# A change to a kernel

A Trainium2 kernel in Tile. Each change is traced through the code before it is run; then its result is given, and at the end why.

## The inputs

From the reference program:

~~~python
D_MODEL = 1024
BATCH = 1
SEQ = 512
DEPTH = 1
N_HEADS_A = 8
HEAD_DIM = 64
N_KV_GROUPS = 2
Q_PER_GROUP = N_HEADS_A // N_KV_GROUPS
D_ATTN = N_HEADS_A * HEAD_DIM
D_KV = N_KV_GROUPS * HEAD_DIM
CMP_BLOCK = 32
CMP_STRIDE = 16
CMP_HIDDEN = 256
SLC_BLOCK = 64
N_SELECT = 16
N_LOCAL = 2
WINDOW = 512
Q_CHUNK = 128
ATTN_SCALE = HEAD_DIM ** -0.5
NEG = -1e30
FORCE_SCORE = 1e4
D_RNN = D_MODEL
N_RNN_BLOCKS = 16
RNN_BLOCK = D_RNN // N_RNN_BLOCKS
CONV_WIDTH = 4
LRU_C = 8.0
D_FF = 4 * D_MODEL
EPS = 1e-6
IN_SIZES = (D_ATTN, D_KV, D_KV, D_KV, D_KV, D_KV, D_KV, N_HEADS_A * 3, D_RNN, D_RNN, D_MODEL, D_MODEL)
IN_SPLITS = tuple(int(v) for v in np.cumsum(IN_SIZES)[:-1])
D_IN = int(sum(IN_SIZES))
kernel_name = "hybrid_nsa_rglru_gated_block"
~~~

The reference program's inputs, by name, type and shape:

~~~text
x: float32 [1, 512, 1024]
norm1_w: float32 [1, 1024]
w_in: float32 [1, 1024, 5400]
cmp_pos_k: float32 [1, 32, 64]
cmp_pos_v: float32 [1, 32, 64]
cmp_k_w1: float32 [1, 2048, 256]
cmp_k_w2: float32 [1, 256, 64]
cmp_v_w1: float32 [1, 2048, 256]
cmp_v_w2: float32 [1, 256, 64]
conv_w: float32 [1, 4, 1024]
conv_b: float32 [1, 1024]
lru_w_a: float32 [1, 16, 64, 64]
lru_b_a: float32 [1, 1024]
lru_w_i: float32 [1, 16, 64, 64]
lru_b_i: float32 [1, 1024]
lru_lambda: float32 [1, 1024]
w_up_attn: float32 [1, 512, 1024]
w_up_rnn: float32 [1, 1024, 1024]
w_out: float32 [1, 1024, 1024]
norm2_w: float32 [1, 1024]
mlp_w1: float32 [1, 1024, 4096]
mlp_w2: float32 [1, 4096, 1024]
final_norm_w: float32 [1024]
~~~

## The kernel

This version passes the check below. Parts that the changes do not touch are left out, as marked.

~~~python
from contextlib import ExitStack
import concourse.bass as bass
import concourse.tile as tile
from concourse import mybir
from concourse._compat import with_exitstack
F32 = mybir.dt.float32
F32R = mybir.dt.float32r
BF16 = mybir.dt.bfloat16
NW = 10
AF = mybir.ActivationFunctionType
OP = mybir.AluOpType
AX = mybir.AxisListType
P = 128
S = 512
D = 1024
KD = D // P
NH = 8
NG = 2
DH = 64
NT = S // P
NCB = 32
EPS = 1e-6
ASC = DH ** -0.5
NEG = -1e30
FT = 32
CDF = 1
NTMP = 13
NWARM = 10
DMA_AHEAD = 5
CONV_AHEAD = 2
AV_LAG = 2
PORD = (1, 5, 6, 2, 7, 4, 3)
PLAST = (1, 5, 6, 2, 7, 4, 3)
SDVE = (15, 103)
PW = (1, 5, 6, 2, 7, 4, 3)
UORD = (0, 4, 1, 5, 2, 6, 3, 7)
WLO = "dd" * 14
HSEQ = "0PP1PP2PP3P"
TD = 2
QL = 6
YPOOL = (0,)
ML = 6
HLO = "dd"
ELO = "dd" * 7
LLO = "dd" * 14
PARTS = 2
MID = "kvgccccSTgcccc"
EAHEAD = (0, 0)
HPT = "mm"
HQD = 4
KPD = 3
XSTEP = 2
XN = 3
SCT = "av"
CDEL = 0
GSTEP = (2,) * 16
VEC = {}
_o = 0
for _n, _w in (("n1", 8), ("n2", 8), ("cw", 32), ("cb", 8), ("ba", 8), ("bi", 8), ("lam", 8)):
    VEC[_n] = (_o, _o + _w)
    _o += _w
NVEC = _o
RORDER = [(0, 0)] + [x for c in range(1, 8) for x in ((0, c), (1, c - 1))] + [(1, 7)]
@with_exitstack
def kernel_body(ctx: ExitStack, tc: tile.TileContext, a, out: bass.AP):
    nc = tc.nc
    pe, act, dve, pool, sp = nc.tensor, nc.scalar, nc.vector, nc.gpsimd, nc.sync
    const = ctx.enter_context(tc.tile_pool(name="const", bufs=1))
    ring = ctx.enter_context(tc.tile_pool(name="ring", bufs=1))
    wpool = ctx.enter_context(tc.tile_pool(name="wpool", bufs=3))
    tmp = ctx.enter_context(tc.tile_pool(name="tmp", bufs=NTMP))
    small = ctx.enter_context(tc.tile_pool(name="small", bufs=4))
    psum = ctx.enter_context(tc.tile_pool(name="psum", bufs=2, space=bass.MemoryType.PSUM))
    ctx.enter_context(tc.manual_schedule(engines={nc.tensor.engine, nc.sync.engine}))
    early = tc.manual_schedule(engines={pe.engine, sp.engine, act.engine, dve.engine, pool.engine})
    early.__enter__()
    def f(x):
        return x.bitcast(F32)
    RING = {"X": 16, "A": 8, "B": 8, "R": 16, "T": 8}
    def rt(tag, name, dt=F32):
        return ring.tile([P, S], dt, name=name, tag=tag, bufs=RING[tag])
    def tt(name, shape=None, dt=F32):
        return tmp.tile(shape or [P, S], dt, name=name, tag="tmp")
    def wt(name, dt=F32R):
        return wpool.tile([P, 1024], dt, name=name, tag="w", bufs=NW)
    def pt(tag, name, shape=None):
        return psum.tile(shape or [P, S], F32, name=name, tag=tag)
    def st(name, shape):
        return small.tile(shape, F32, name=name)
    warm = const.tile([P, S], BF16, name="warm")
    dve.memset(warm, 0.0)
    tiny = const.tile([P, 1], F32, name="tiny")
    dve.memset(tiny, 0.0)
    act.activation(tiny, tiny, AF.Exp)
    wps = pt("av", "warm_ps")
    for _ in range(NWARM):
        pe.matmul(wps, lhsT=warm[:, 0:P], rhs=warm, start=True, stop=True)
    vec = const.tile([P, NVEC], F32, name="vec")
    sp.dma_start(vec, a["vec"])
    def v(n, c, k=1):
        o = VEC[n][0] + c * k
        return vec[:, o:o + k]
    jobs = []
    hw = set()
    def job(src, n=1024, lo="dd", hi="aa", by="sw"):
        if by == "hw":
            hw.add(len(jobs))
        jobs.append((src, n, lo + hi))
    for t in range(4):
        job(None)
    job(a["wz"][0], by="hw")
    job(a["wz"][1], by="hw")
    VK = ((0, 3), (3, 6), (6, 8))
    for k0, k1 in VK:
        job(a["wv"][:, k0 * 280:k1 * 280], (k1 - k0) * 280, by="hw")
    job(a["wz"][2])
    job(a["wz"][3])
    for t in range(20, 36):
        job(a["wz"][t])
    tail = [a["wz"][4 + 2 * c + kind] for kind, c in RORDER] + [a["wua"][n] for n in range(4)]
    for w in tail:
        job(w)
    for j in UORD:
        job(a["wur"][j])
    WHEAD = len(jobs)
    for n, p in enumerate(PW):
        for u in range(2):
            jobs.append((("w", p, u), 1024, WLO[4 * n + 2 * u:][:2] + "aa"))
    CH = [[2 * n, 2 * n + 1] for n in range(6)] + [[12, 13, 14, 15]]
    NC = len(CH)
    CH = dict(enumerate(CH), w=[100, 101, 102, 103])
# ... lines 132 to 137 left out
    LHEAD = len(jobs) + len(units) - 14
# ... lines 139 to 145 left out
    raws, convs = {}, {}
    nxt = {"dma": 0, "conv": 0, "use": 0}
    def load(n):
        src, w, _ = jobs[n]
        if n in hw:
            raws[n] = const.tile([P, 1024], F32, name="vraw", tag="big", bufs=2) if n > 5 else wt("wraw", F32)
            sp.dma_start(raws[n][:, :w], src)
        else:
            raws[n] = wt("whi")
            pool.dma_start(raws[n][:, :w], src)
    def conv(n):
        src, w, _ = jobs[n]
        if n in hw:
            hi, lo = wt("whi"), wt("wlo")
            q = w // 2
            for m in range(2):
                sl = slice(m * q, (m + 1) * q)
                act.copy(hi[:, sl], raws[n][:, sl])
                pump(1, lambda sl=sl: dve.tensor_tensor(
                    lo[:, sl], raws[n][:, sl], f(hi[:, sl]), op=OP.subtract))
            pump(0)
        else:
            hi, lo = raws[n], wt("wlo")
            act.activation(lo[:, :w], f(hi[:, :w]), AF.Copy, scale=-1.0)
            pool.dma_start(lo[:, :w], src, accum_op=OP.add)
        convs[n] = (hi, lo)
        done.add(n)
    done = set()
    def dma_to(i):
        while nxt["dma"] <= min(i, len(jobs) - 1):
            n = nxt["dma"]
            src, w, _ = jobs[n]
            if n >= 4 and not isinstance(src, tuple):
                if n not in raws:
                    load(n)
                nxt["dma"] += 1
                continue
            if isinstance(src, tuple):
                if src[0] == NC - 1 and PLAST.index(src[1]) == 2 and nxt["use"] <= LHEAD:
                    break
                if src[0] == "w" and PW.index(src[1]) == 2 and nxt["use"] <= WHEAD:
                    break
                p_dma(*src)
                nxt["dma"] += 1
                continue
# ... lines 191 to 198 left out
            nxt["dma"] += 1
    def split(hi, lo, src, eng="d", he="a"):
        if he == "a":
            act.copy(hi, src)
        else:
            dve.tensor_copy(hi, src)
        (pool if eng == "p" else dve).tensor_tensor(lo, src, f(hi), op=OP.subtract)
    def conv_to(i, parts=1):
        while nxt["conv"] <= min(i, len(jobs) - 1):
            n = nxt["conv"]
            src, w, eng = jobs[n]
            dma_to(n)
            if not isinstance(src, tuple):
                if n not in done:
                    conv(n)
            else:
                hi = wt("whi")
                lo = wt("wlo")
                q = -(-w // (2 * parts)) * 2
                for m in range(parts):
                    sl = slice(m * q, min(w, (m + 1) * q))
                    if isinstance(jobs[n][0], tuple):
                        fn = lambda hi=hi, lo=lo, sl=sl, n=n, eng=eng, m=m: p_conv(jobs[n][0], m, hi[:, sl], lo[:, sl], eng[m])
                    else:
                        fn = lambda hi=hi, lo=lo, sl=sl, n=n, eng=eng, m=m: split(hi[:, sl], lo[:, sl], raws[n][:, sl], eng[m % 2], eng[2 + m % 2])
                    if m == 0:
                        fn()
                    else:
                        defer(m, fn)
                convs[n] = (hi, lo)
            nxt["conv"] += 1
    RPOS = {0: [(0, 0)], 1: [(0, 1)], 2: [(1, 1)], 3: [(1, 0)]}
    RW = {0: [(0, 0)], 1: [(0, 1)], 2: [(1, 1), (1, 0)]}
    if PW[1] == 2:
        RW = {0: [(0, 0)], 1: [(1, 0)], 2: [(0, 1), (1, 1)]}
    RLAST = {0: [(0, 0)], 1: [(0, 1)], 2: [(1, 1), (1, 0)]}
    BUSE = {1: (0, 0), 5: (0, 0), 6: (0, 0), 7: (0, 1), 2: (1, 0), 4: (0, 0), 3: (1, 1)}
    PREP = {5: ((0, 0), (0, 1), (0, 0)), 6: ((0, 0), (1, 1), (0, 0)), 7: ((0, 1), (1, 1), (0, 1)),
            4: ((0, 0), (1, 0), (0, 0))}
    AFTER = {1: (5,), 5: (6, 7), 6: (4,)}
    braw = {}
    def p_dma(n, prod, u):
# ... lines 241 to 243 left out
        if n == "w":
            if pos == 2 and u == 0:
                for x, y in RW[2][::-1] if RW[2][0] == (1, 1) else RW[2]:
                    for pr in CH[n]:
# ... lines 248 to 256 left out
        for x, y in (RLAST if last else RPOS).get(pos, ()):
            for pr in prs:
                r = rt("R" if last and x else "B", f"braw{pr}_{x}{y}")
                sp.dma_start(r, a["w2"][pr * 2 + x, y])
                braw[pr, x, y] = r
    def p_conv(key, m, hi, lo, eng):
        n, prod, u = key
        pr = CH[n][2 * u + m]
        split(hi, lo, braw[(pr,) + BUSE[prod]], eng)
        for nx in AFTER.get(prod, ()):
            o, i0, i1 = (braw[(pr,) + k] for k in PREP[nx])
            pool.tensor_tensor(o, i0, i1, op=OP.subtract)
    def wnext():
        i = nxt["use"]
        nxt["use"] += 1
        if ahead[0]:
            conv_to(i)
            dma_to(i + ahead[0])
            conv_to(i + ahead[1], PARTS)
        return convs.pop(i) if i in convs else raws[i]
    lanes = []
    late = []
    def pump(n, fn=None):
        if fn:
            late.append(fn)
        while len(late) > n:
            late.pop(0)()
# ... lines 284 to 287 left out
    def defer(n, fn):
        deferred.append((slot[0] + n, fn))
    def tick():
        slot[0] += 1
        due = [x for x in deferred if x[0] <= slot[0]]
        deferred[:] = [x for x in deferred if x[0] > slot[0]]
        for _, fn in due:
            fn()
        for ln in list(lanes):
            if next(ln, "end") == "end":
                lanes.remove(ln)
    def drain():
        while lanes or deferred:
            tick()
# ... lines 302 to 304 left out
    for i in range(NT):
        for c in range(2):
            xq[i, c] = tt(f"xq{i}{c}")
            sp.dma_start(xq[i, c], a["xt"][i, c])
    posr = const.tile([P, 2, 16], F32, name="posr")
    sp.dma_start(posr, a["pos"])
    craw = []
    def c_load():
        t = const.tile([P, 1024], F32, name=f"craw{len(craw)}", tag="big", bufs=2)
        sp.dma_start(t, a["cw1"][len(craw)])
        craw.append(t)
    ones = const.tile([P, P], F32, name="ones")
    dve.memset(ones, 1.0)
    ident = const.tile([P, P], F32, name="ident")
    pool.affine_select(ident, ones, pattern=[[-1, P]], compare_op=OP.is_equal, fill=0.0,
                       base=0, channel_multiplier=1)
    mhalf = const.tile([P, NT], F32, name="mhalf")
    dve.memset(mhalf, -0.5)
    def ss_pow(ps, nt, name, r):
        ms = st(name + "_ms", [P, nt])
        dve.tensor_tensor(ms, ps[:, :, 0], ps[:, :, 1], op=OP.add)
        dve.tensor_scalar(ms, ms, 1.0 / D, EPS, op0=OP.mult, op1=OP.add)
        pool.tensor_tensor(r, ms, mhalf[:, :nt], op=OP.pow)
        return r
    def ss_bcast(r, nt, name):
        pb = pt("av", name + "_b", [P, nt * P])
        for i in range(nt):
            pe.matmul(pb[:, i * P:(i + 1) * P], lhsT=r[:, i:i + 1].to_broadcast([P, P]), rhs=ident,
                      start=(i == 0), stop=True, skip_group_check=True)
        return pb
    o1 = tt("o1", [P, NT, NCB])
    pool.memset(o1, 1.0)
    m01 = const.tile([P, NT, NCB], F32, name="m01")
    pool.affine_select(m01, o1, pattern=[[P, NT], [-16, NCB]], compare_op=OP.is_ge, fill=0.0,
                       base=-31, channel_multiplier=1)
    mneg = const.tile([P, NT, NCB], F32, name="mneg")
    tri = const.tile([P, P], BF16, name="tri")
    pool.affine_select(tri, warm[:, 0:P], pattern=[[-1, P]], compare_op=OP.is_ge, fill=NEG,
                       base=0, channel_multiplier=1)
    identb = const.tile([P, P], BF16, name="identb")
    uc = const.tile([P, 8], F32, name="uc")
    ac = const.tile([P, 8], F32, name="ac")
    hb = const.tile([P, 16], F32, name="hb")
# ... lines 348 to 373 left out
    sel = const.tile([P, DH], F32, name="sel")
    pool.tensor_tensor(sel, ident[:, 0:DH], ident[:, DH:P], op=OP.add)
    consts = constants()
    ssq1 = const.tile([P, NT, 2], F32, name="ssq1")
    qps = [pt("mm", "q0"), pt("mm", "q1"), pt("s", "q2"), pt("s", "q3")]
    rb = const.tile([P, S], F32, name="rb")
    xwh, xwl, wq = [], [], []
    for k in range(KD):
        if k % 2 == 0:
# ... lines 383 to 385 left out
            nxt["use"] += 1
            nxt["conv"] += 1
        hs = slice((k % 2) * S, (k % 2 + 1) * S)
        xh = rt("R", f"xwh{k}", F32R)
        xl = rt("R", f"xwl{k}", F32R)
        act.copy(wh2[:, hs], raw[:, hs])
        act.activation(xh, xT[k], AF.Identity, scale=v("n1", k))
        dve.tensor_tensor(wl2[:, hs], raw[:, hs], f(wh2[:, hs]), op=OP.subtract)
        dve.scalar_tensor_tensor(xl, xT[k], v("n1", k), f(xh), op0=OP.mult, op1=OP.subtract)
        xwh.append(xh)
        xwl.append(xl)
        wq.append((wh2[:, hs], wl2[:, hs]))
        next(consts, None)
    for i in range(NT):
        for c in range(2):
            act.activation(xq[i, c], xq[i, c], AF.Square, accum_out=ssq1[:, i, c:c + 1])
    rc = const.tile([P, NT], F32, name="rc")
    rch = const.tile([P, NT], F32, name="rch")
    for k in range(KD):
        for t in range(3):
            for j in range(4):
                cs = slice(j * P, (j + 1) * P)
                l_, r_ = ((wq[k][0], xwh[k]), (wq[k][1], xwh[k]), (wq[k][0], xwl[k]))[t]
                pe.matmul(qps[j], lhsT=l_[:, cs], rhs=r_, start=(k == 0 and t == 0),
                          stop=(k == KD - 1 and t == 2))
        if k == 5:
            conv(4)
            rs_ = ss_pow(ssq1, NT, "n1", rc)
            dve.tensor_scalar(rch, rc, 0.5, None, op0=OP.mult)
        if k == 5:
            conv(5)
        if k == 6:
            rb_ps = ss_bcast(rs_, NT, "n1")
            act.copy(rb, rb_ps)
            conv(6)
            conv(7)
            load(9)
            load(8)
            c_load()
        if k == 1:
            load(4)
            load(5)
            load(6)
            load(7)
    nxt["use"], nxt["conv"] = 4, max(4, nxt["conv"])
    xnh, xnl = [], []
    for k in range(KD):
        xnh.append(rt("X", f"xnh{k}", F32R))
        xnl.append(rt("X", f"xnl{k}", F32R))
    def xn_part(k0, k1):
        for k in range(k0, k1):
            x32 = tt("x32")
            dve.scalar_tensor_tensor(x32, xT[k], v("n1", k), rb, op0=OP.mult, op1=OP.mult)
            act.copy(xnh[k], x32)
            pump(1, lambda k=k, x32=x32: dve.tensor_tensor(xnl[k], x32, f(xnh[k]), op=OP.subtract))
    qs = [rt("A", f"qs{h}", F32R) for h in range(NH)]
    def q_evac(j):
        q32 = tt("q32")
        dve.tensor_tensor(q32, qps[j], rb, op=OP.mult)
        e, o = qs[2 * j], qs[2 * j + 1]
        act.copy(e[0:64], q32[0:64])
        act.copy(o[64:128], q32[64:128])
        def lo():
            dve.tensor_tensor(e[64:128], q32[0:64], f(e[0:64]), op=OP.subtract)
            dve.tensor_tensor(o[0:64], q32[64:128], f(o[64:128]), op=OP.subtract)
        pump(1, lo)
    def unit_mm(ps, w, ah, al, ks, first=True, last=True, sl=slice(0, S), o=0, ticks=True):
        wh, wl = w
        n = len(ks)
        for i, k in enumerate(ks):
            c = slice(o + i * P, o + (i + 1) * P)
            pe.matmul(ps, lhsT=wh[:, c], rhs=ah[k][:, sl], start=(first and i == 0), stop=False)
            pe.matmul(ps, lhsT=wl[:, c], rhs=ah[k][:, sl], start=False, stop=False)
            pe.matmul(ps, lhsT=wh[:, c], rhs=al[k][:, sl], start=False, stop=(last and i == n - 1))
            if ticks and i % step[0] == step[0] - 1 and i < n - 1:
                tick()
    def full_unit(ah, al, name, evac, tag="mm"):
        w = wnext()
        ps = pt(tag, name)
        unit_mm(ps, w, ah, al, range(KD))
        evac(ps)
        tick()
    def z_unit(name, evac, tag="mm"):
        full_unit(xnh, xnl, name, evac, tag)
    def xw_unit(name, evac, tag):
        full_unit(xwh, xwl, name, evac, tag)
    kh, kl = {}, {}
    def k_evac(ps, br):
        k32 = tt("k32")
        dve.tensor_tensor(k32, ps, rb, op=OP.mult)
        for g in range(NG):
            rs, ro = slice(g * 64, g * 64 + 64), slice(64 - g * 64, 128 - g * 64)
            h = rt("B", f"kh{br}{g}", F32R)
            l = rt("B", f"kl{br}{g}", F32R)
            act.copy(h[rs], k32[rs])
            kh[br, g], kl[br, g] = h, l
        def lo():
            for g in range(NG):
                rs, ro = slice(g * 64, g * 64 + 64), slice(64 - g * 64, 128 - g * 64)
                h, l = kh[br, g], kl[br, g]
                dve.tensor_tensor(l[rs], k32[rs], f(h[rs]), op=OP.subtract)
                act.copy(h[ro], k32[rs])
                act.copy(l[ro], f(l[rs]))
        pump(1, lo)
    for j in range(4):
        q_evac(j)
    conv(9)
    load(10)
    xn_part(0, 3)
    conv(10)
    xw_unit("k0", lambda ps: k_evac(ps, 0), "t")
    conv(8)
    c_load()
    load(11)
    xn_part(3, 8)
    conv(11)
    pump(0)
    xw_unit("k1", lambda ps: k_evac(ps, 1), "t")
    vs = [const.tile([P, 2, NG, P], F32R, name=f"vs{i}", tag="vs", bufs=NT) for i in range(NT)]
    gt = const.tile([P, NT, 24], F32, name="gt")
    vps = [pt("mm", "v0"), pt("mm", "v1"), pt("s", "v2"), pt("s", "v3")]
    for k0, k1 in VK:
        wh, wl = wnext()
        for k in range(k0, k1):
            ws = slice((k - k0) * 280, (k - k0 + 1) * 280)
            for i in range(NT):
                isl = slice(i * P, (i + 1) * P)
                o_ = vps[i][:, :280]
                pe.matmul(o_, lhsT=xwh[k][:, isl], rhs=wh[:, ws], start=(k == 0), stop=False)
                pe.matmul(o_, lhsT=xwh[k][:, isl], rhs=wl[:, ws], start=False, stop=False)
                pe.matmul(o_, lhsT=xwl[k][:, isl], rhs=wh[:, ws], start=False, stop=(k == KD - 1))
        tick()
    for i in (2, 3, 0, 1):
        pv = vps[i][:, 0:256].rearrange("p (b g d) -> p b g d", b=2, g=NG)
        act.activation(vs[i][:, :, :, 0:64], pv, AF.Copy, scale=rc[:, i:i + 1])
        act.activation(gt[:, i, :], vps[i][:, 256:280], AF.Tanh, scale=rch[:, i:i + 1])
        for b in range(2):
            dve.scalar_tensor_tensor(vs[i][:, b, :, 64:128], pv[:, b], rc[:, i:i + 1], f(vs[i][:, b, :, 0:64]),
                                     op0=OP.mult, op1=OP.subtract)
        dve.tensor_scalar(gt[:, i, :], gt[:, i, :], 0.5, 0.5, op0=OP.mult, op1=OP.add)
    cw2k = const.tile([P, 2, P], F32, name="cw2k")
    sp.dma_start(cw2k, a["cw2k"])
    cw2v = const.tile([P, 2, DH], F32, name="cw2v")
    sp.dma_start(cw2v, a["cw2v"])
    kcd = const.tile([P, NG, 2, NCB], F32R, name="kcd")
    vcs = const.tile([2 * NCB, NG, P], F32R, name="vcs")
    ready = {}
    def gelu_t(x, t):
        act.activation(t, x, AF.Square)
        dve.tensor_scalar(t, t, 0.044715, 1.0, op0=OP.mult, op1=OP.add)
        dve.tensor_tensor(t, t, x, op=OP.mult)
        act.activation(t, t, AF.Tanh, scale=0.7978845608028654)
    def big(name, shape, dt=F32):
        return const.tile(shape, dt, name=name, tag="big", bufs=2)
    tc_ = {}
    tg_ = {}
    def t_evac(ps, w):
        for c in range(4):
            t = ring.tile([P, 4, 2, DH], F32R, name=f"tc{c}", tag="T", bufs=8)
            tv = t.rearrange("p j l (g n) -> p l g j n", g=NG)
            for g in range(NG):
                act.copy(tv[:, 0, g, :, NCB - 1], posr[:, w, c * 4:c * 4 + 4])
                dve.tensor_tensor(tv[:, 1, g, :, NCB - 1], posr[:, w, c * 4:c * 4 + 4],
                                  f(tv[:, 0, g, :, NCB - 1]), op=OP.subtract)
            tc_[w, c] = t
            tg_[w, c] = tv
        def part(c):
            m, s0 = c // 2, (c % 2) * 8
            for g in range(NG):
                pv = ps[g * 64:g * 64 + 64].rearrange("p (n s) -> p n s", s=16)
                for hf in range(2):
                    hs = slice(hf * 64, hf * 64 + 64)
                    src = pv[:, m:m + NCB - 1, s0 + hf:s0 + hf + 7:2]
                    h, l = (tg_[w, c][hs, x, g, :, 0:NCB - 1].rearrange("p j n -> p n j") for x in range(2))
                    act.copy(h, src)
                    pump(2, lambda l=l, h=h, src=src: dve.tensor_tensor(l, src, f(h), op=OP.subtract))
        for c in range(4):
            part(c)
    def cmp_finish(hp, w):
        hs = tt("hs", [P, 2 * P])
        act.copy(hs, hp)
        for _ in range(HQD):
            yield
        hq = pt("t", "hq", [P, 2, NG, NCB])
        for hf in range(2):
            pe.matmul(hq[:, hf].rearrange("p g n -> p (g n)"), lhsT=hs[:, hf * P:hf * P + P], rhs=sel,
                      start=(hf == 0), stop=True, skip_group_check=True)
        hx = tt("hx", [P, 2, NG, NCB])
        t1 = tt("ht1", [P, 2, NG, NCB])
        act.copy(t1, hq)
        for hf in range(2):
            dve.tensor_scalar(hx[:, hf], t1[:, hf], t1[:, hf, 0, NCB - 1:NCB], None, op0=OP.add)
        yield
        act.activation(t1, hx, AF.Square)
        dve.tensor_scalar(t1, t1, 0.044715, 1.0, op0=OP.mult, op1=OP.add)
        dve.tensor_tensor(t1, t1, hx, op=OP.mult)
        yield
        act.activation(t1, t1, AF.Tanh, scale=0.7978845608028654)
        dve.tensor_scalar(t1, t1, 0.5, 0.5, op0=OP.mult, op1=OP.add)
        dve.tensor_tensor(hx, hx, t1, op=OP.mult)
        for _ in range(KPD):
            yield
        if w == 0:
            kp = pt("t", "kp", [P, NG * NCB])
            for hf in range(2):
                pe.matmul(kp, lhsT=cw2k[:, hf, :], rhs=hx[:, hf].rearrange("p g n -> p (g n)"),
                          start=(hf == 0), stop=(hf == 1))
            kpv = kp.rearrange("p (g n) -> p g n", g=NG)
            act.copy(kcd[:, :, 0], kpv)
            dve.tensor_tensor(kcd[:, :, 1], kpv, f(kcd[:, :, 0]), op=OP.subtract)
        else:
            vp = pt("t", "vp", [NCB, NG, DH])
            for g in range(NG):
                for hf in range(2):
                    pe.matmul(vp[:, g, :], lhsT=hx[:, hf, g, :], rhs=cw2v[:, hf, :],
                              start=(g == 0 and hf == 0), stop=(hf == 1), skip_group_check=True)
            for m in range(2):
                rs = slice(m * NCB, (m + 1) * NCB)
                act.copy(vcs[rs, :, 0:64], vp)
                dve.tensor_tensor(vcs[rs, :, 64:128], vp, f(vcs[0:NCB, :, 0:64]), op=OP.subtract)
        yield
        ready["c", w] = True
    def cmp_units():
        for w in range(2):
            hp = pt(HPT, f"hid{w}", [P, 2 * P])
            for c in range(4):
                ws = cconv.pop(0)
                for jj in range(4):
                    for m in range(2):
                        pe.matmul(hp, lhsT=tc_[w, c][:, jj].rearrange("p l n -> p (l n)"),
                                  rhs=ws[m][:, jj * 256:jj * 256 + 256],
                                  start=(c == 0 and jj == 0 and m == 0), stop=(c == 3 and jj == 3 and m == 1))
                if c == 3:
                    lanes.append(cmp_finish(hp, w))
                yield
    ath = [rt("T", f"ath{k}", F32R) for k in range(4)]
    atl = [rt("T", f"atl{k}", F32R) for k in range(4)]
    def av_evac(av, g, i):
        up = tt("up", [64, S])
        act.copy(up, av[64:128])
        a32 = tt("a32", [P, 2, P])
        avv = av[0:64].rearrange("p (j e t) -> p j e t", j=2, e=2)
        upv = up.rearrange("p (j e t) -> p j e t", j=2, e=2)
        for e in range(2):
            dve.tensor_tensor(a32[e * 64:(e + 1) * 64], avv[:, :, e, :], upv[:, :, e, :], op=OP.add)
        def fin():
            for j in range(2):
                c = g * 2 + j
                cs = slice(i * P, (i + 1) * P)
                act.copy(ath[c][:, cs], a32[:, j, :])
                dve.tensor_tensor(atl[c][:, cs], a32[:, j, :], f(ath[c][:, cs]), op=OP.subtract)
        defer(1, fin)
    pcs = {}
    def cmp_probs(i):
        while ("c", 0) not in ready:
            yield
        for _ in range(CDEL):
            yield
        sc = pt(SCT, "sc", [P, NH, 2, NCB])
        for h in range(NH):
            g = h // 4
            pe.matmul(sc[:, h], lhsT=qs[h][:, i * P:(i + 1) * P], rhs=kcd[:, g],
                      start=(h == 0), stop=True, skip_group_check=True)
        pc = small.tile([P, NH, NCB], F32, name="pc", bufs=1)
        dve.scalar_tensor_tensor(pc, sc[:, :, 1], ASC, mneg[:, i, None, :].to_broadcast([P, NH, NCB]),
                                 op0=OP.mult, op1=OP.add)
        dve.scalar_tensor_tensor(pc, sc[:, :, 0], ASC, pc, op0=OP.mult, op1=OP.add)
        mx = st("cmx", [P, NH])
        dve.tensor_reduce(mx, pc, op=OP.max, axis=AX.X)
        dve.tensor_tensor(pc, pc, mx[:, :, None].to_broadcast([P, NH, NCB]), op=OP.subtract)
        yield
        act.activation(pc, pc, AF.Exp)
        yield
        dve.tensor_tensor(pc, pc, m01[:, i, None, :].to_broadcast([P, NH, NCB]), op=OP.mult)
        sm = st("csm", [P, NH])
        dve.tensor_reduce(sm, pc, op=OP.add, axis=AX.X)
        dve.tensor_scalar(sm, sm, 1e-20, None, op0=OP.max)
        dve.reciprocal(sm, sm)
        dve.tensor_tensor(sm, sm, gt[:, i, 0:24:3], op=OP.mult)
        dve.tensor_tensor(pc, pc, sm[:, :, None].to_broadcast([P, NH, NCB]), op=OP.mult)
        yield
        pcs[i] = pc
    items = [(i, g, br) for i in range(NT) for g in range(NG) for br in range(2)]
    probs = {}
    def s_lane():
        for n, (i, g, br) in enumerate(items):
# ... lines 672 to 679 left out
            per = S // nk if i < 2 else 1
            if i >= 2 and n % 2:
                store = [big("pr", [P, 2, 512]) for _ in range(2)]
                heads = [store[r // 2][:, r % 2, 0:nk] for r in range(4)]
            else:
                store = [tt("pr", [P, per, nk]) for _ in range(4 // per)]
                heads = [store[r // per][:, r % per, :] for r in range(4)]
            for h0 in range(0, 4, hpb):
# ... lines 688 to 695 left out
                pe.matmul(sb[:, :, i * P:nk], lhsT=identb, rhs=tri[:, None, :].to_broadcast([P, hpb, P]),
                          start=False, stop=True, skip_group_check=True)
                hsl = slice(h0, h0 + hpb)
                dve.tensor_reduce(mx[:, hsl], sb, op=OP.max, axis=AX.X)
                dve.tensor_scalar(nb[:, hsl], mx[:, hsl], -ASC, None, op0=OP.mult)
                def exps(h0=h0, sb=sb, heads=heads, nb=nb, sm=sm, hpb=hpb):
                    for r in range(hpb):
                        c = slice(h0 + r, h0 + r + 1)
                        act.activation(heads[h0 + r], sb[:, r, :], AF.Exp, bias=nb[:, c], scale=ASC,
                                       accum_out=sm[:, c])
# ... lines 706 to 708 left out
                    def fin(n=n, i=i, g=g, br=br, sm=sm, heads=heads):
                        rr = st("rr", [P, 4])
                        dve.tensor_scalar(rr, sm, 1e-20, None, op0=OP.max)
                        dve.reciprocal(rr, rr)
                        dve.tensor_tensor(rr, rr, gt[:, i, g * 12 + br + 1:g * 12 + br + 11:3], op=OP.mult)
                        for r in range(4):
                            dve.tensor_scalar(heads[r], heads[r], rr[:, r:r + 1], None, op0=OP.mult)
                        probs[n] = heads
                    defer(2, fin)
                yield
        ready["s", 0] = True
    def tr_step(src, rows, w_, av, first, last, fin=None):
        tp = pt("t", "tp", [rows, 4, P])
        for r in range(4):
            pe.transpose(tp[:, r, :], src(r), ident)
        tpv = tp.rearrange("p r t -> p (r t)")
        if rows == P:
            th = tt("th", [rows, S], F32R)
            tl = tt("tl", [rows, S], F32R)
            split(th, tl, tpv)
            parts = (th, tl)
        else:
            th = tt("th", [2 * rows, S], F32R)
            act.copy(th[0:rows], tpv)
            dve.tensor_tensor(th[rows:2 * rows], tpv, f(th[0:rows]), op=OP.subtract)
            parts = (th,)
        def mm():
            for m, t in enumerate(parts):
                pe.matmul(av, lhsT=w_, rhs=t, start=(first and m == 0), stop=(last and m == len(parts) - 1))
            if fin:
                fin()
        defer(AV_LAG, mm)
    def tr_lane():
        for n, (i, g, br) in enumerate(items):
            while n not in probs:
                yield
            for _ in range(1 if n else TD):
                yield
            if br == 0:
                av = pt("av", "av")
            if g == 0 and br == 0:
                lanes.append(cmp_probs(i))
            heads = probs.pop(n)
            for kb in range(i + 1):
                tr_step(lambda r: heads[r][:, kb * P:(kb + 1) * P], P, vs[kb][:, br, g, :], av,
                        br == 0 and kb == 0, False)
                if kb == i:
                    ready["tr", n] = True
                yield
            if br == 1:
                while i not in pcs or ("c", 1) not in ready:
                    yield
                tr_step(lambda r: pcs[i][:, g * 4 + r, :], NCB, vcs[:, g, :], av, False, True,
                        lambda av=av, g=g, i=i: av_evac(av, g, i))
                yield
    tga, tgb = [], []
    def gate_evac(n, ps):
        t = rt("R", f"tg{n}")
        act.activation(t, ps, AF.Tanh, scale=0.5)
        (tga if n < 8 else tgb).append(t)
    cconv = []
    def c_split():
        n = c_split.n
        if n == 8:
            return
        c_split.n += 1
        hi, lo = wt("chi"), wt("clo")
        for m in range(2):
            sl = slice(m * S, (m + 1) * S)
            act.copy(hi[:, sl], craw[n][:, sl])
            pump(1, lambda sl=sl: dve.tensor_tensor(lo[:, sl], craw[n][:, sl], f(hi[:, sl]), op=OP.subtract))
        cconv.append((hi, lo))
        if len(craw) < 8:
            c_load()
    c_split.n = 0
    cmp = cmp_units()
    ng = 0
    extra = {"k": lambda: (c_split(), c_split(), load(12)), "v": lambda: (conv(12), c_split()), "g": c_split}
    for x in MID + "g" * (16 - MID.count("g")):
        if ng < 1 and x in extra:
            extra[x]()
        if x == "c":
            next(cmp)
            c_split()
            if len(craw) > 5 and 13 not in raws:
                load(13)
            if len(craw) > 6 and 13 not in done:
                conv(13)
            tick()
        elif x == "T":
            pump(0)
            early.__exit__(None, None, None)
            ahead[:] = DMA_AHEAD, CONV_AHEAD
            lanes.append(tr_lane())
        elif x == "S":
            lanes.append(s_lane())
        elif x == "k":
            z_unit("kc", lambda ps: t_evac(ps, 0), "av")
        elif x == "v":
            z_unit("vc", lambda ps: t_evac(ps, 1), "av")
        else:
            step[0] = GSTEP[ng]
            z_unit(f"g{ng}", lambda ps, n=ng: gate_evac(n, ps))
            ng += 1
    while ("s", 0) not in ready:
        tick()
    ahead[:] = DMA_AHEAD, CONV_AHEAD
    step[0] = XSTEP
    xc, gg = {}, {}
    def xr_evac(c, ps):
        x = rt("A", f"xc{c}")
        act.activation(x, ps, AF.Identity, scale=v("cw", c * 4 + 3), bias=v("cb", c))
        for sft in (1, 2, 3):
            dve.scalar_tensor_tensor(x[:, sft:], ps[:, :S - sft], v("cw", c * 4 + 3 - sft), x[:, sft:],
                                     op0=OP.mult, op1=OP.add)
        xc[c] = x
    def gr_evac(c, ps):
        x = rt("B", f"gr{c}")
        act.copy(x, ps)
        t = tt("gt1")
        act.activation(t, x, AF.Square)
        dve.tensor_scalar(t, t, 0.044715, 1.0, op0=OP.mult, op1=OP.add)
        def g1():
            dve.tensor_tensor(t, t, x, op=OP.mult)
            act.activation(t, t, AF.Tanh, scale=0.7978845608028654)
        def g2():
            dve.scalar_tensor_tensor(x, t, 1.0, x, op0=OP.add, op1=OP.mult)
            gg[c] = x
        defer(1, g1)
        defer(2, g2)
    lru = {}
    def lru_lane():
        while ("tr", len(items) - 1) not in ready:
            yield
        for c in range(KD):
            if c % 4 == 0:
                h = big("lwh", [P, 1024], F32R)
                l = big("lwl", [P, 1024], F32R)
                for q in range(2):
                    qsl = slice(q * 512, q * 512 + 512)
                    raw = tt("lwraw", [P, 512])
                    sp.dma_start(raw, a["lw"][c // 4][:, qsl])
                    split(h[:, qsl], l[:, qsl], raw)
                    yield
            while c not in xc:
                yield
            xh = tt("xch", dt=F32R)
            xl = tt("xcl", dt=F32R)
            split(xh, xl, xc[c])
            for _ in range(4):
                yield
            tr = tt("lt")
            if c < 4:
                ti = tt("lti")
            else:
                ti = const.tile([P, S], F32, name=f"lti{c}", tag="vs", bufs=NT)
            for w, t in ((0, tr), (1, ti)):
                cs = slice(((c % 4) * 2 + w) * P, ((c % 4) * 2 + w + 1) * P)
                ps = pt("s", f"lg{w}")
                pe.matmul(ps, lhsT=h[:, cs], rhs=xh, start=True, stop=False)
# ... lines 869 to 871 left out
            def p1(c=c, tr=tr, ti=ti):
                dve.scalar_tensor_tensor(xc[c], ti, 1.0, xc[c], op0=OP.add, op1=OP.mult)
                act.activation(ti, tr, AF.Exp, scale=ac[:, c:c + 1], bias=ac[:, c:c + 1])
                act.activation(tr, tr, AF.Tanh, scale=uc[:, c:c + 1], bias=uc[:, c:c + 1])
            def p2(c=c, tr=tr, ti=ti):
                dve.tensor_scalar(tr, tr, 1e-30, None, op0=OP.max)
                dve.scalar_tensor_tensor(xc[c], ti, 1.0, xc[c], op0=OP.add, op1=OP.mult)
                lru[c] = (ti, tr)
# ... lines 880 to 882 left out
            if c % 4 == 3:
                while c not in lru or c not in gg:
                    yield
                lanes.append(scan_lane(range(c - 3, c + 1)))
    rn = {}
    rnh, rnl = [None] * 8, [None] * 8
    def rn_split(c):
        rnh[c] = rt("X", f"rnh{c}", F32R)
        rnl[c] = rt("X", f"rnl{c}", F32R)
        act.activation(rnh[c], rn[c], AF.Copy, scale=0.25)
        dve.scalar_tensor_tensor(rnl[c], rn[c], 0.25, f(rnh[c]), op0=OP.mult, op1=OP.subtract)
    def scan_lane(cs):
        for c in cs:
# ... lines 896 to 908 left out
    for n, (kind, c) in enumerate(RORDER):
        if n == XN:
            step[0] = 3
        if kind:
            z_unit(f"gr{c}", lambda ps: gr_evac(c, ps))
        else:
            z_unit(f"xr{c}", lambda ps: xr_evac(c, ps))
    def rn_lane():
        for c in range(4):
            rn_split(c)
            yield
# ... lines 920 to 930 left out
    def combos(p, x, h, tags=("X", "X", "A")):
        e, q = hp_, hf32
        if x == 0:
            t = const.tile([P, S], F32R, name=f"ha{p}", tag="vs", bufs=NT)
            split(t[:, 0:256], t[:, 256:512], h[:, 0:256])
            sb = tt("sb")
            pool.tensor_tensor(sb[:, 0:256], h[:, 0:256], h[:, 256:512], op=OP.subtract)
            q[p] = (h, sb)
            e[p, 1] = (t[:, 0:256], t[:, 256:512])
# ... lines 940 to 944 left out
        e[p, 4] = (hh[:, 256:512], hl[:, 256:512])
        sa = tt("sa")
        en = dve if p in SDVE else pool
        en.tensor_tensor(sa[:, 0:256], h0[:, 256:512], h[:, 256:512], op=OP.add)
        en.tensor_tensor(sa[:, 256:512], sa[:, 0:256], h0[:, 0:256], op=OP.subtract)
        en.tensor_tensor(sb[:, 256:512], h[:, 0:256], sa[:, 256:512], op=OP.subtract)
        def fin():
            for t, tag, pr in ((sa, tags[1], (5, 6)), (sb, tags[2], (7, 3))):
                sh, sl = rt(tag, f"sh{p}", F32R), rt(tag, f"sl{p}", F32R)
                split(sh, sl, t)
                for m in range(2):
                    ms = slice(m * 256, (m + 1) * 256)
                    e[p, pr[m]] = (sh[:, ms], sl[:, ms])
        if CDF:
# ... lines 959 to 961 left out
    def ur_evac(j, ps):
        dve.scalar_tensor_tensor(tgb[j], tgb[j], 1.0, ps, op0=OP.add, op1=OP.mult)
        dve.tensor_tensor(tga[j], tga[j], tgb[j], op=OP.add)
        combos(100 + j % 4, j // 4, tga[j], ("A", "B", "X"))
    for j in UORD:
        full_unit(rnh, rnl, f"ur{j}", lambda ps: ur_evac(j, ps))
    x2 = [[None] * 2 for _ in range(NT)]
    for i in range(NT):
# ... lines 970 to 977 left out
    ssq = const.tile([P, NT, 2], F32, name="ssq")
    r2 = const.tile([P, NT], F32, name="r2")
    hnh = [rt("R", f"hnh{j}", F32R) for j in range(KD)]
    hnl = [rt("R", f"hnl{j}", F32R) for j in range(KD)]
    def sumsq(i, c):
        junk = tt("junk")
        act.activation(junk, x2[i][c], AF.Square, accum_out=ssq[:, i, c:c + 1])
    def hn_lane(c, tags):
        for jj in range(4):
            j = c * 4 + jj
            tp = pt(tags[jj % len(tags)], f"xt{j}")
            for i in range(NT):
                pe.transpose(tp[:, i * P:(i + 1) * P], x2[i][c][:, jj * P:(jj + 1) * P], ident)
            act.activation(hnh[j], tp, AF.Identity, scale=v("n2", j))
            dve.scalar_tensor_tensor(hnl[j], tp, v("n2", j), f(hnh[j]), op0=OP.mult, op1=OP.subtract)
            yield
    def norm2():
        ms = st("n2_ms", [P, NT])
        dve.tensor_tensor(ms, ssq[:, :, 0], ssq[:, :, 1], op=OP.add)
        dve.tensor_scalar(ms, ms, 1.0 / D, EPS, op0=OP.mult, op1=OP.add)
        dve.reciprocal(r2, ms)
    bank = {}
    PTAG = {1: "s", 6: "s", 7: "s", 5: "t", 3: "t", 2: "av", 4: "av"}
    ADDS = {1: ((0, 0),), 6: ((0, 1),), 7: ((1, 0), (1, 1)), 5: ((1, 1),), 3: ((0, 1),), 2: ((0, 0),), 4: ((1, 0),)}
    LASTADD = {n: {y: p for p in o for y in ADDS[p]} for n, o in (("w", PW), (NC - 1, PLAST))}
    def p_mm(n, prod, u, q, w):
        wh, wl = w
        fresh = u == 0 and prod in (1, 5, 2, 4)
        end = 2 * u + 2 == len(CH[n])
        if fresh:
            bank[PTAG[prod], q] = pt(PTAG[prod], f"p{n}_{prod}{q}")
        ps = bank[PTAG[prod], q]
        for m in range(2):
            ah, al = hp_[CH[n][2 * u + m], prod]
            qs_ = slice(q * P, (q + 1) * P)
            ws = slice(m * S, (m + 1) * S)
            pe.matmul(ps, lhsT=ah[:, qs_], rhs=wh[:, ws], start=(fresh and m == 0), stop=False,
                      skip_group_check=True)
            pe.matmul(ps, lhsT=ah[:, qs_], rhs=wl[:, ws], start=False, stop=False, skip_group_check=True)
            pe.matmul(ps, lhsT=al[:, qs_], rhs=wh[:, ws], start=False, stop=(end and m == 1),
                      skip_group_check=True)
        if end:
            for t, c in ADDS[prod]:
                acc(n, 2 * t + q, c, ps, n in LASTADD and LASTADD[n][t, c] == prod)
        tick()
    def p_unit(n, prod, u):
        w = wnext()
        for q in range(2):
            p_mm(n, prod, u, q, w)
    def p_last(n, prod):
        ws = [wnext(), wnext()]
        for q in range(2):
            for u in range(2):
                p_mm(n, prod, u, q, ws[u])
    def h_evac(b, ps):
        h = tt("h32")
        act.activation(h, ps, AF.Relu)
        dve.tensor_tensor(h, h, h, op=OP.mult)
        combos(b // 2, b % 2, h)
    def h_unit(b):
        full_unit(hnh, hnl, f"h{b}", lambda ps: h_evac(b, ps))
    fins, pend = {}, []
    def flush():
        while pend:
            pend.pop(0)()
    def acc(n, i, c, ps, sq):
        dve.scalar_tensor_tensor(x2[i][c], ps, 0.5 if n == "w" else r2[:, i:i + 1], x2[i][c],
                                 op0=OP.mult, op1=OP.add)
        if n == NC - 1:
            flush()
        if not sq:
            return
        sumsq(i, c)
        if n == "w":
            return
        if i not in fins:
            m0 = st("n3_m0", [P, 1])
            dve.tensor_scalar(m0, ssq[:, i, c:c + 1], 1.0 / D, EPS, op0=OP.mult, op1=OP.add)
# ... lines 1056 to 1063 left out
        def fin():
            y0, y1 = rt("R", f"y{i}0"), rt("R", f"y{i}1")
            if i in YPOOL:
                pool.tensor_tensor(y0, xf, rs.to_broadcast([P, S]), op=OP.mult)
            else:
                act.activation(y0, xf, AF.Copy, scale=rs)
            dve.scalar_tensor_tensor(y1, x2[i][c], rs, fwb[c], op0=OP.mult, op1=OP.mult)
            for cc, y in ((c, y1), (c0, y0)) if i in YPOOL else ((c0, y0), (c, y1)):
                sp.dma_start(out[i, cc], y)
# ... lines 1073 to 1091 left out
    for x in units[2:]:
        if isinstance(x, str):
            h_unit(int(x[1:]))
        elif x[0] < NC - 1 or x[1] not in PLAST[QL:]:
            p_unit(*x)
        elif x[2] == 0:
# ... lines 1098 to 1102 left out
def kernel(**inputs):
# ... lines 1104 to 1109 left out
    def cols(x):
        return x.reshape(-1, P).T
    def tiles(w):
        k, m = w.shape
        return np.ascontiguousarray(
            w.reshape(k // P, P, m // P, P).transpose(2, 1, 0, 3).reshape(m // P, P, k))
# ... lines 1116 to 1134 left out
    arr["cw1"] = np.concatenate(cw1, axis=0)
    w2k = g["cmp_k_w2"][0].reshape(2, P, DH).transpose(1, 0, 2)
    arr["cw2k"] = np.concatenate([w2k, w2k], axis=2)
    arr["cw2v"] = g["cmp_v_w2"][0].reshape(2, P, DH).transpose(1, 0, 2)
    pos = [g[n][0].reshape(16, 2, DH).transpose(1, 2, 0).reshape(P, 1, 16) for n in ("cmp_pos_k", "cmp_pos_v")]
    arr["pos"] = np.concatenate(pos, axis=1)
    lw = np.zeros((KD, P, 2, P), np.float32)
    for w, n in enumerate(("lru_w_a", "lru_w_i")):
        b = g[n][0].reshape(KD, 2, DH, DH)
        for h in range(2):
            lw[:, h * DH:(h + 1) * DH, w, h * DH:(h + 1) * DH] = b[:, h]
    arr["lw"] = lw.reshape(2, 4, P, 256).transpose(0, 2, 1, 3).reshape(2, P, 1024)
    ua = tiles(g["w_up_attn"][0])
# ... lines 1148 to 1156 left out
    for n, x in arr.items():
        x = np.ascontiguousarray(x)
        arrays[f"in_{n}_dram"] = x
        aps[n] = nc.dram_tensor(f"in_{n}_dram", x.shape, _mybir.dt.from_np(x.dtype), kind="ExternalInput").ap()
    o = nc.dram_tensor("out_0_dram", (NT, 2, P, S), F32, kind="ExternalOutput").ap()
# ... lines 1162 to 1167 left out
~~~

## The check

Each version is built for the chip and then run in the instruction-level simulator with its race detector on. The run must end, and the outputs must be finite and agree with the reference within bounds. A version can fail by a data race, a semaphore race, a deadlock, NaN or inf, wrong values, a read of memory that it has not written, or a refusal by the build. The simulator fills memory that was never written with NaN and refuses most reads of bytes that still belong to an earlier tile. Tile gives a tile its slot at its first write; tiles of one tag take their slots in the order in which the code first writes them, while other ready work may be reordered; a deadlock over slots is found when the kernel is built.

## Change 1, to the kernel above

~~~diff
--- before.py
+++ after.py
@@ -53,7 +53,7 @@
 XN = 3
 SCT = "av"
 CDEL = 0
-GSTEP = (2,) * 16
+GSTEP = (2,) * 13 + (1,) * 3
 VEC = {}
 _o = 0
 for _n, _w in (("n1", 8), ("n2", 8), ("cw", 32), ("cb", 8), ("ba", 8), ("bi", 8), ("lam", 8)):
@@ -491,16 +491,17 @@
         q_evac(j)
     conv(9)
     load(10)
-    xn_part(0, 3)
-    conv(10)
+    xn_part(0, 4)
     xw_unit("k0", lambda ps: k_evac(ps, 0), "t")
+    xn_part(4, 6)
     conv(8)
     c_load()
     load(11)
-    xn_part(3, 8)
+    conv(10)
+    xn_part(6, 8)
+    xw_unit("k1", lambda ps: k_evac(ps, 1), "t")
+    pump(0)
     conv(11)
-    pump(0)
-    xw_unit("k1", lambda ps: k_evac(ps, 1), "t")
     vs = [const.tile([P, 2, NG, P], F32R, name=f"vs{i}", tag="vs", bufs=NT) for i in range(NT)]
     gt = const.tile([P, NT, 24], F32, name="gt")
     vps = [pt("mm", "v0"), pt("mm", "v1"), pt("s", "v2"), pt("s", "v3")]
@@ -538,29 +539,24 @@
     def big(name, shape, dt=F32):
         return const.tile(shape, dt, name=name, tag="big", bufs=2)
     tc_ = {}
-    tg_ = {}
     def t_evac(ps, w):
-        for c in range(4):
-            t = ring.tile([P, 4, 2, DH], F32R, name=f"tc{c}", tag="T", bufs=8)
-            tv = t.rearrange("p j l (g n) -> p l g j n", g=NG)
+        for m in range(2):
+            if m and not w:
+                conv(12)
+            T = tt("T", [P, 8, NG, NCB])
             for g in range(NG):
-                act.copy(tv[:, 0, g, :, NCB - 1], posr[:, w, c * 4:c * 4 + 4])
-                dve.tensor_tensor(tv[:, 1, g, :, NCB - 1], posr[:, w, c * 4:c * 4 + 4],
-                                  f(tv[:, 0, g, :, NCB - 1]), op=OP.subtract)
-            tc_[w, c] = t
-            tg_[w, c] = tv
-        def part(c):
-            m, s0 = c // 2, (c % 2) * 8
+                dve.tensor_copy(T[:, :, g, NCB - 1], posr[:, w, m * 8:m * 8 + 8])
             for g in range(NG):
                 pv = ps[g * 64:g * 64 + 64].rearrange("p (n s) -> p n s", s=16)
                 for hf in range(2):
-                    hs = slice(hf * 64, hf * 64 + 64)
-                    src = pv[:, m:m + NCB - 1, s0 + hf:s0 + hf + 7:2]
-                    h, l = (tg_[w, c][hs, x, g, :, 0:NCB - 1].rearrange("p j n -> p n j") for x in range(2))
-                    act.copy(h, src)
-                    pump(2, lambda l=l, h=h, src=src: dve.tensor_tensor(l, src, f(h), op=OP.subtract))
-        for c in range(4):
-            part(c)
+                    o_ = T[hf * 64:hf * 64 + 64, :, g, 0:NCB - 1].rearrange("p j n -> p n j")
+                    act.copy(o_, pv[:, m:m + NCB - 1, hf::2])
+            for c in (2 * m, 2 * m + 1):
+                t = ring.tile([P, 4, 2, DH], F32R, name=f"tc{c}", tag="T", bufs=8)
+                src = T[:, (c % 2) * 4:(c % 2) * 4 + 4].rearrange("p j g n -> p j (g n)")
+                act.copy(t[:, :, 0], src)
+                pump(1, lambda t=t, src=src: dve.tensor_tensor(t[:, :, 1], src, f(t[:, :, 0]), op=OP.subtract))
+                tc_[w, c] = t
     def cmp_finish(hp, w):
         hs = tt("hs", [P, 2 * P])
         act.copy(hs, hp)
@@ -783,11 +779,14 @@
     c_split.n = 0
     cmp = cmp_units()
     ng = 0
-    extra = {"k": lambda: (c_split(), c_split(), load(12)), "v": lambda: (conv(12), c_split()), "g": c_split}
+    extra = {"k": lambda: (load(12), c_split()), "v": c_split, "g": c_split}
     for x in MID + "g" * (16 - MID.count("g")):
         if ng < 1 and x in extra:
             extra[x]()
         if x == "c":
+            if not cconv:
+                c_split()
+            pump(0)
             next(cmp)
             c_split()
             if len(craw) > 5 and 13 not in raws:
~~~

### Trace

1. Hunks in order.
   - `GSTEP`: units g13 to g15 get step 1, so there are more `tick()` calls inside them.
   - Prologue: `xn_part` is cut 4/2/2, `conv(10)` moves behind `load(11)`, and `conv(11)` moves behind the k1 unit and `pump(0)`. This touches tag "w" (10 slots), "big" (2), "X", tmp and the `late` list.
   - `t_evac`: PSUM goes to a tmp tile `T` [P,8,2,32], then to four `tc` tiles of tag "T". `conv(12)` sits inside. `tg_` and `part` are removed.
   - `extra`: one `c_split` instead of two at "k", `load(12)` first, and no `conv(12)` at "v".
   - "c" branch: a guard split and `pump(0)` before `next(cmp)`.

2. "w" slots in the prologue. After the q phase the live tiles are hi/lo of jobs 4, 5, 6, 7 (8 tiles) and job 9's hi. `conv(9)` adds a lo, giving 10. Can `load(10)` get a slot? It waits for job 4, which is read by k0 on PE. PE needs only `xwh`, job 4 and a "t" bank, so k0 runs and 8 remain. With `load(10)` the count is 9.

3. `conv(8)`: its hi makes 10, and its lo must wait for job 5. Job 5 is read by k1, which the code places later. Does k1 need anything queued behind that DVE write? It needs `xwh/xwl`, job 5 and the second "t" bank; k0 and k1 are the only "t" tiles here. PE proceeds, and the live tiles become 6, 7, 9, 10hi and 8: nine. `load(11)` makes 10.

4. `conv(10)` lo needs an eleventh slot, so ScalarE stands until job 6 is released by the first `VK` chunk. That chunk needs banks v0 to v3, that is q0 to q3 released, and `q_evac` reads those before all of this. PE order is k0, k1, v chunk, and none of them waits for `conv(10)` or `xn_part(6, 8)`. After the chunk there are 9, and with `conv(10)` 10. `conv(11)` lo then waits for job 7, released by chunk two. The third chunk reads job 8, converted earlier. No cycle forms.

5. `late` list. `xn_part(0,4)` leaves k=3's lo pending. `k_evac` pushes it out and leaves its own. `xn_part(4,6)` flushes that, and `conv(8)` ends in `pump(0)`. `xn_part(6,8)` leaves k=7, k1's `pump(1, lo)` emits it, and the new `pump(0)` emits k1's lo. All `xnl` are therefore written before `kc` reads them. "big" order stays raw8, then craw1 after `conv(8)`.

6. `t_evac` values. Formerly position s = (c%2)*8 + hf + 2j. Now `pv[:, m:m+NCB-1, hf::2]` gives s = hf + 2J with J = 0..7; for hf=1 that is 1,3..15, eight elements. Tile c takes J = (c%2)*4 + j, so s is the same. The destination `T[hf*64.., :, g, 0:31]` rearranged to p n j is 31 by 8, matching the source. Column 31 comes from `posr[:, w, m*8:m*8+8]`, eight values, which for c=2m+1 are c*4..c*4+3. These match the old columns.

7. Is `T` wholly written before `act.copy(t[:, :, 0], src)`? Two hf, two g, n 0..30 on ScalarE and n=31 on VectorE cover all 512 elements. `(g n)` is contiguous 64 = `DH`. `t[:, :, 0]` and `t[:, :, 1]` are [P,4,64], both produced as F32R outputs. The lo source is `T` in SBUF, so the late lambda no longer reads PSUM. VectorE gets two SBUF inputs starting at partition 0, the same quadrant. The 2 KiB size fits a tmp slot.

8. `conv(12)` at w=0, m=1. `raws[12]` exists because `extra["k"]` runs `load(12)` before the unit. Slots before k: jobs 9, 10, 11 = 6; `load(12)` 7; c0 9. kc releases job 9: 7; `conv(12)` 8. v: c1 10; vc releases job 10: 8. g: c2 10; g0 releases job 11: 8. g1 later pops `convs[12]`, which is set.

9. "c" branch, first trip: `cconv` holds c0..c2, the guard does nothing, and `pump(0)` emits any pending lo halves, including the last `tc` lo and c2's. Pop c0 (6), split c3 (8). craw lengths: 2 initially, 3 after k, 4 after v, 5 after g, 6 now, so `load(13)` makes 9. Second: pop c1, split c4 (9), length 7, `conv(13)` 10. Third: pop c2, split c5 (10), length 8. Fourth: pop c3, split c6 (10). Split c3 finds two slots already free; each later one needs a slot or two freed by matmuls of the same trip.

10. c7 is now split only in trip five, after "T". Does g1's look-ahead starve it? At "T" the live tiles are 12, 13, c4, c5, c6 = 10. g1's `wnext` issues loads 14..17 and the lo of `conv(14)` before c7 in tag order. g1 frees job 12: 14, 15. Trip five frees c4: 16, 17. Trip six frees c5: lo14 and chi7. Trip seven frees c6: clo7. Trip eight reads c7. PE meets g1, trips 5, 6, 7 and 8 in that order, and trips 5 to 7 need no later tile. Their bank hid1 ("mm") needs hid0 released, which the `cmp_finish` copy does. It closes, but with little slack.

11. The late half of c7's lo: trip five leaves it pending, and trip six's `pump(0)` emits it, before trip eight. craw7 holds a "big" slot until that split. `s_lane` asks for "big" only at i >= 2 with odd n, item 9. g1 gives four ticks before trip five, so the request comes later. Part of `s_lane` is left out, but at least one `yield` per `h0` trip is printed.

12. "T" tag: eight `tc` tiles, then `ath/atl`, first written in `av_evac` after `("c", 1)` is ready, hence after trip eight. The order is unchanged.

13. `GSTEP`: step 1 gives 7 inner ticks in g13..g15. Lanes use tags "s", "t" and "av", while these units hold "mm". The lanes wait on `ready` and `probs` in code, and the loop `while ("s", 0) not in ready` already ticks them with no unit between. No read moves ahead of its writer.

14. Weighing. No certain fault was found. The riskiest place is the slot chain around c7 and jobs 14 to 17; it is closed by PE trips five to seven, which read `cconv` tiles whose last pending half the `pump(0)` of "T" emits, before g1. Second is the `T` staging tile, closed by the full coverage in step 7. The left-out parts of the lanes leave some risk of a slot cycle. The forecast is a pass.

Verdict before the run: it passes the check (chance of passing: 82 in 100).

### Result

The version passed the check. It also gave the right result on a Trainium2 chip.

## Why change 1 passed

A near version read memory that it had not written, or went out of bounds:

~~~text
RuntimeError: Attempt to read data for sbuf tensor clo_1064 (id: 218) accessed memory that's potentially conflicting with
  - chi_942 (line 85, id: 196)
~~~

From that version to this one:

~~~diff
--- before.py
+++ after.py
@@ -787,4 +787,5 @@
             if not cconv:
                 c_split()
+            pump(0)
             next(cmp)
             c_split()
~~~

The weak place is the eighth compression weight. `extra` at "k" now makes one `c_split` instead of two, so splits 0, 1 and 2 fall at k, v, g, splits 3 to 6 in "c" trips one to four, and split 7 in trip five, after the `pump(0)` of "T". In the passing kernel, split 7 came in trip four and that `pump(0)` wrote its last half.

`c_split` queues each low half with `pump(1, ...)`, which leaves columns 512 to 1023 of `clo` pending. From trip six on, `if n == 8: return` leaves without pumping. In trip eight `cmp_units` reads `ws[1]` of split 7 in full. The new `pump(0)` before `next(cmp)` emits the pending half in trip six, on the printed lines, well before that read.

The near version differs by that line alone and stops with a read of `clo_1064` against `chi_942`: likely split 7's low tile, whose first half had taken the slot while the second half still held the bytes of an older `chi`. That missing write comes from the printed code; the message names the tiles, and the trip is inferred. The code's emission order decides it: the deferred write must be issued before the matmul that reads it.

The trace in hindsight. Step 11 decided it: "trip six's `pump(0)` emits it, before trip eight" is the line the near version lacks, though step 14 ranked the slot chain as riskier.
Step 4 is false in "After the chunk there are 9, and with `conv(10)` 10. `conv(11)` lo then waits for job 7": jobs 7, 8, 9 with the high halves of 10 and 11 make 8, `conv(10)` 9, `conv(11)` 10, with no wait.
Step 9 is false in "including the last `tc` lo": the split at "g" had already emitted it, so only split 2's second half was pending.
Step 2 is false in "PE needs only `xwh`, job 4 and a "t" bank": k0 also reads `xwl`, which was written before the q matmuls, so its conclusion stands.
Step 11 is inexact in "craw7 holds a "big" slot until that split": the deferred half still reads `craw[7]`, and it is emitted only by trip six's `pump(0)`, five ticks after g1 begins and not four.
The build and run settle the slot doubts of steps 4 and 10 for this version. Steps 11 and 13 rest partly on left-out lines of `s_lane`.

To carry over. When a split with a deferred second half moves past the flush that used to follow it, find which later call still emits that half before its reader, counting early returns such as `if n == 8: return` as no flush.
